# A change to a kernel

A Trainium2 kernel in Tile for eight cores. Each change is traced through the code before it is run; then its result is given, and at the end why.

## The inputs

From the reference program:

~~~python
D_MODEL = 1024
BATCH = 1
SEQ = 512
DEPTH = 1
MIX_WIDTH = D_MODEL
CONV_WIDTH = D_MODEL // 2
CONV_GROUPS = 8
CONV_GROUP_DIM = CONV_WIDTH // CONV_GROUPS
CONV_KSIZE = 31
GMLP_WIDTH = MIX_WIDTH - CONV_WIDTH
GMLP_HEADS = 8
GMLP_HEAD_DIM = GMLP_WIDTH // GMLP_HEADS
CHUNK = 128
N_GROUPS = 4
EXPERTS_PER_GROUP = 8
N_EXPERTS = N_GROUPS * EXPERTS_PER_GROUP
TOP_K_INNER = 2
D_EXPERT = D_MODEL // 4
N_MOD = 6
EPS = 1e-6
kernel_name = "hybrid_conv_gmlp_hmoe_block"
_drawn_inputs = setup_float32
def setup_float32(seed: int = 0) -> dict:
    key = jax.random.key(0)
    ks = jax.random.split(key, 24)
    f32 = jnp.float32
    L, D = DEPTH, D_MODEL
    n = lambda k, shape, s: jax.random.normal(k, shape, f32) * s
    return {
        "x": n(ks[0], (BATCH, SEQ, D), 1.0),
        "c": n(ks[1], (BATCH, D), 1.0),
        "w_ada": n(ks[2], (L, D, N_MOD * D), 0.5 * D ** -0.5),
        "b_ada": n(ks[3], (L, N_MOD * D), 0.01),
        "g_mix": 1.0 + n(ks[4], (L, D), 0.02),
        "w_in": n(ks[5], (L, D, 2 * MIX_WIDTH), D ** -0.5),
        "conv_w": n(ks[6], (L, CONV_KSIZE, CONV_WIDTH), CONV_KSIZE ** -0.5),
        "conv_b": n(ks[7], (L, CONV_WIDTH), 0.01),
        "conv_ln_g": 1.0 + n(ks[8], (L, CONV_GROUPS, CONV_GROUP_DIM), 0.02),
        "conv_ln_b": n(ks[9], (L, CONV_GROUPS, CONV_GROUP_DIM), 0.01),
        "sgu_ln_g": 1.0 + n(ks[10], (L, GMLP_HEADS, GMLP_HEAD_DIM), 0.02),
        "sgu_ln_b": n(ks[11], (L, GMLP_HEADS, GMLP_HEAD_DIM), 0.01),
        "sgu_w": n(ks[12], (L, GMLP_HEADS, CHUNK, CHUNK), CHUNK ** -0.5),
        "sgu_b": 1.0 + n(ks[13], (L, GMLP_HEADS, CHUNK), 0.1),
        "w_out": n(ks[14], (L, MIX_WIDTH, D), MIX_WIDTH ** -0.5),
        "g_ffn": 1.0 + n(ks[15], (L, D), 0.02),
        "w_coarse": n(ks[16], (L, D, N_GROUPS), D ** -0.5),
        "b_coarse": n(ks[17], (L, N_GROUPS), 0.01),
        "w_fine": n(ks[18], (L, N_GROUPS, D, EXPERTS_PER_GROUP), D ** -0.5),
        "b_fine": n(ks[19], (L, N_GROUPS, EXPERTS_PER_GROUP), 0.01),
        "w_gate": n(ks[20], (L, N_EXPERTS, D, D_EXPERT), D ** -0.5),
        "w_up": n(ks[21], (L, N_EXPERTS, D, D_EXPERT), D ** -0.5),
        "w_down": n(ks[22], (L, N_EXPERTS, D_EXPERT, D), D_EXPERT ** -0.5),
        "g_final": 1.0 + n(ks[23], (D,), 0.02),
    }
def setup_float32(seed=0):
    import zlib
    import numpy as np
    out = dict(_drawn_inputs(seed))
    spreads = {}
    factors = {'b_ada': 4.465,
     'g_mix': 7.957,
     'conv_b': 8.0,
     'conv_ln_g': 8.0,
     'conv_ln_b': 64.0,
     'sgu_ln_g': 8.0,
     'sgu_ln_b': 8.0,
     'sgu_b': 3.194,
     'g_ffn': 5.961,
     'b_coarse': 8.0,
     'b_fine': 8.0,
     'g_final': 8.541}
    for name, (base, spread) in spreads.items():
        noise = np.random.default_rng([zlib.crc32(name.encode()), seed]).standard_normal(out[name].shape)
        drawn = base * np.exp(spread * noise) if base else spread * noise
        out[name] = __import__('jax').numpy.asarray(drawn.astype(out[name].dtype))
    for name, factor in factors.items():
        out[name] = (out[name] * factor).astype(out[name].dtype)
    return out
def setup_inputs():
    return {k: jnp.asarray(v).astype(jnp.bfloat16) for k, v in setup_float32(0).items()}
~~~

## The kernel

This version passes the check below.

~~~python
from concourse import mybir
import concourse.bass as bass
F32 = mybir.dt.float32
BF = mybir.dt.bfloat16
F16 = mybir.dt.float16
ALU = mybir.AluOpType
ACT = mybir.ActivationFunctionType
AX = mybir.AxisListType
GROUPS = [list(range(8))]
ALL8 = ("core_a", "core_b", "hbm")
EPS = 1e-6
W = 96
WIN = (0, 32, 128, 160)
CAP = 64
FULL = 128
WIDE = 1.3359375
def input_shard_spec():
    return {
        "c": (None, ALL8),
        "w_ada": (None, ALL8, None),
        "conv_w": (None, None, ALL8),
        "conv_b": (None, ALL8),
        "conv_ln_g": (None, ALL8, None),
        "conv_ln_b": (None, ALL8, None),
        "sgu_ln_g": (None, ALL8, None),
        "sgu_ln_b": (None, ALL8, None),
        "sgu_w": (None, ALL8, None, None),
        "sgu_b": (None, ALL8, None),
    }
def kernel(tc, ins, outs):
    nc = tc.nc
    with tc.sbuf_pool(name="sb", bufs=1) as P, tc.psum_pool(name="ps", bufs=8) as PP:
        with tc.manual_schedule(engines={mybir.EngineType.PE, mybir.EngineType.Activation, mybir.EngineType.DVE, mybir.EngineType.SP}):
            body(tc, nc, P, PP, ins, outs)
def body(tc, nc, P, PP, ins, outs):
    V, A, T, G, SP = nc.vector, nc.scalar, nc.tensor, nc.gpsimd, nc.sync
    def ps(shape, dt=F32):
        return PP.tile(shape, dt, name="ps", tag="p")
    def exchange(dst, src, stream, **pattern):
        with tc.collective(replica_groups=GROUPS, shared_outs=[dst], sems=1, stream=stream) as cc:
            (r,) = cc.sems
            inc = cc.remote_dma_broadcast_einops(dst, src, remote_sem=r, **pattern)
            cc.wait_inc(r, inc, acquire=[dst])
    def after(later, first):
        tc.add_manual_dep(later.ins, first.ins.name, mybir.DependencyInfo(mybir.DependencyClass.Sync, mybir.DependencyReason.DATA), reason="order")
    c_sb = P.tile([128, 1], BF, name="c_sb")
    SP.dma_start(out=c_sb[:], in_=ins["c"][0].unsqueeze(1))
    ada = P.tile([128, 6144], BF, name="ada", tag="t4")
    SP.dma_start(out=ada[:, 0:2048], in_=ins["w_ada"][0, :, 0:2048])
    stA = P.tile([128, 128], BF, name="stA")
    A.dma_start(out=stA[0:48, :], in_=ins["b_ada"][0].rearrange("(a b) -> a b", b=128))
    A.dma_start(out=stA[48:56, :], in_=ins["g_mix"][0].rearrange("(a b) -> a b", b=128))
    x_sb = P.tile([128, 4, 1024], BF, name="x_sb", tag="t1")
    xv = ins["x"][0].rearrange("(a p) d -> p a d", p=128)
    for h in range(2):
        SP.dma_start(out=x_sb[:, 2 * h:2 * h + 2, :], in_=xv[:, 2 * h:2 * h + 2, :])
    identf = P.tile([128, 128], F32, name="identf")
    V.memset(identf[:], 1.0)
    G.affine_select(out=identf[:], in_=identf[:], pattern=[[1, 128]], compare_op=ALU.is_equal, fill=0.0, base=0, channel_multiplier=-1)
    stB = P.tile([128, 128], BF, name="stB")
    V.memset(stB[:], 0.0)
    G.dma_start(out=stB[0:31, 0:64], in_=ins["conv_w"][0])
    sw = P.tile([128, 128], BF, name="sw")
    G.dma_start(out=sw[:], in_=ins["sgu_w"][0, 0])
    betab = P.tile([128, 64], BF, name="betab")
    G.dma_start(out=betab[:], in_=ins["sgu_ln_b"][0, 0].partition_broadcast(128))
    sb_row = P.tile([1, 128], BF, name="sb_row")
    G.dma_start(out=sb_row[:], in_=ins["sgu_b"][0])
    cb_row = P.tile([1, 64], BF, name="cb_row")
    G.dma_start(out=cb_row[:], in_=ins["conv_b"][0:1, :])
    G.dma_start(out=stB[31:32, 0:64], in_=ins["conv_ln_g"][0])
    G.dma_start(out=stB[32:33, 0:64], in_=ins["conv_ln_b"][0])
    G.dma_start(out=stB[31:32, 64:128], in_=ins["sgu_ln_g"][0])
    stC = P.tile([8, 128], BF, name="stC")
    brow = P.tile([1, 36], BF, name="brow")
    gfr = P.tile([64, 1024], BF, name="gfr")
    sg = P.tile([128, 1], F32, name="sg")
    A.activation(sg[:], c_sb[:], ACT.Sigmoid)
    A.dma_start(out=stC[:], in_=ins["g_ffn"][0].rearrange("(a b) -> a b", b=128))
    A.dma_start(out=brow[:, 0:4], in_=ins["b_coarse"][0:1, :])
    A.dma_start(out=brow[:, 4:36], in_=ins["b_fine"][0:1].rearrange("o g e -> o (g e)"))
    ones = P.tile([128, 128], BF, name="ones")
    V.memset(ones[:], 1.0)
    wz = P.tile([128, 512], BF, name="wz")
    V.memset(wz[:], 0.0)
    def warm(n):
        p = ps([128, 512])
        for i in range(n):
            T.matmul(p[:], lhsT=wz[:, 0:128], rhs=wz[:], start=True, stop=True)
    warm(8)
    mhalf = P.tile([128, 4], F32, name="mhalf")
    V.memset(mhalf[:], -0.5)
    ident = P.tile([128, 128], BF, name="ident")
    V.tensor_copy(out=ident[:], in_=identf[:])
    ca = P.tile([128, 1], F32, name="ca")
    V.tensor_tensor(out=ca[:], in0=sg[:], in1=c_sb[:], op=ALU.mult)
    chl = P.tile([128, 2], BF, name="chl")
    V.tensor_copy(out=chl[:, 0:1], in_=ca[:])
    V.tensor_tensor(out=chl[:, 1:2], in0=ca[:], in1=chl[:, 0:1], op=ALU.subtract)
    stp = ps([128, 56], BF)
    T.transpose(stp[:], stA[0:56, :], ident[0:56, 0:56])
    cols1 = P.tile([128, 56], F32, name="cols1")
    V.tensor_copy(out=cols1[:], in_=stp[:])
    ident16 = P.tile([128, 128], F16, name="ident16")
    V.tensor_copy(out=ident16[:], in_=identf[:])
    ident2 = P.tile([128, 64], F32, name="ident2")
    V.tensor_tensor(out=ident2[:], in0=identf[:, 0:64], in1=identf[:, 64:128], op=ALU.add)
    def partial_mm(lo, n, name):
        p = ps([128, n, 2])
        for m in range(n):
            T.matmul(p[:, m, :], lhsT=ada[:, (lo + m) * 128:(lo + m + 1) * 128], rhs=chl[:], start=True, stop=True)
        return p
    def partial_send(p, n, name, stream):
        mine = P.tile([128, n], F32, name=name + "_mine")
        red = V.tensor_reduce(out=mine[:], in_=p[:], axis=AX.X, op=ALU.add)
        every = P.tile([128, 8, n], F32, name=name + "_every")
        exchange(every[:], mine[:], stream, repeat="R p m -> S p R m")
        return every, red
    def partial_sum(every, lo, n, name):
        mod = P.tile([128, n], F32, name=name)
        V.tensor_reduce(out=mod[:], in_=every[:].rearrange("p r m -> p m r"), axis=AX.X, op=ALU.add)
        V.tensor_tensor(out=mod[:], in0=mod[:], in1=cols1[:, lo:lo + n], op=ALU.add)
        return mod
    pmod1 = partial_mm(0, 16, "mod1")
    every1, red1 = partial_send(pmod1, 16, "mod1", "s0")
    pid = SP.partition_id()
    vpid = V.partition_id()
    wi = P.tile([128, 8, 4, 64], BF, name="wi", tag="u0")
    wiv = ins["w_in"][0].rearrange("(k p) (s c) -> p k s c", p=128, s=4)
    for slot, s in ((0, 0), (1, 1), (2, 3), (3, 2)):
        d = SP.dma_start(out=wi[:, :, slot, :], in_=wiv[:, :, s, bass.ds(pid * 64, 64)])
        if slot == 1:
            after(d, red1)
    SP.dma_start(out=ada[:, 2048:6144], in_=ins["w_ada"][0, :, 2048:6144])
    wrb = P.tile([128, 8, 36], BF, name="wrb")
    wo = P.tile([128, 8, 1024], BF, name="wo", tag="wo")
    wg = P.tile([128, 4, 8, 256], BF, name="wg")
    wu = P.tile([128, 4, 8, 256], BF, name="wu")
    wd = P.tile([128, 4, 2, 1024], BF, name="wd")
    SP.dma_start(out=wrb[:, :, 0:4], in_=ins["w_coarse"][0].rearrange("(k p) g -> p k g", p=128))
    for g in range(4):
        SP.dma_start(out=wrb[:, :, 4 + 8 * g:12 + 8 * g], in_=ins["w_fine"][0, g].rearrange("(k p) e -> p k e", p=128))
    wo_d, ex_d = [], []
    SP.dma_start(out=gfr[:], in_=ins["g_final"][:].partition_broadcast(64))
    for h in range(2):
        wo_d.append(SP.dma_start(out=wo[64 * h:64 * h + 64], in_=ins["w_out"][0, 512 * h:512 * h + 512].rearrange("(r p) n -> p r n", p=64)))
    for e in range(4):
        ex_d.append(SP.dma_start(out=wg[:, e], in_=ins["w_gate"][0, bass.ds(pid + 8 * e, 1)].rearrange("e (k p) f -> p (e k) f", p=128)))
        ex_d.append(SP.dma_start(out=wu[:, e], in_=ins["w_up"][0, bass.ds(pid + 8 * e, 1)].rearrange("e (k p) f -> p (e k) f", p=128)))
        ex_d.append(SP.dma_start(out=wd[:, e], in_=ins["w_down"][0, bass.ds(pid + 8 * e, 1)].rearrange("e (k p) f -> p (e k) f", p=128)))
    xT = P.tile([128, 8, 512], BF, name="xT", tag="t2")
    ssx = P.tile([128, 4], F32, name="ssx")
    junk = P.tile([128, 2, 1024], BF, name="junk", tag="u1")
    def xsq(a, eng):
        if eng is A:
            A.activation(junk[:, 0, :], x_sb[:, a, :], ACT.Square, accum_out=ssx[:, a:a + 1])
        else:
            eng.scalar_tensor_tensor(out=junk[:, 1, :], in0=x_sb[:, a, :], scalar=1.0, in1=x_sb[:, a, :], op0=ALU.mult, op1=ALU.mult, accum_out=ssx[:, a:a + 1])
    vx = P.tile([128, 4], F32, name="vx")
    rsx = P.tile([128, 4], F32, name="rsx")
    rsb = P.tile([128, 512], F32, name="rsb")
    def xT_half(h):
        for kk in range(2):
            p = ps([128, 4, 256], BF)
            for j in range(4):
                for a in range(2):
                    T.transpose(p[:, j, a * 128:(a + 1) * 128], x_sb[:, 2 * h + a, (4 * kk + j) * 128:(4 * kk + j + 1) * 128], ident[:])
            if kk:
                A.copy(xT[:, 4 * kk:4 * kk + 4, h * 256:(h + 1) * 256], p[:])
            else:
                V.tensor_copy(out=xT[:, 4 * kk:4 * kk + 4, h * 256:(h + 1) * 256], in_=p[:])
    def x_rs(h):
        c = slice(2 * h, 2 * h + 2)
        V.tensor_scalar(vx[:, c], ssx[:, c], 1.0 / 1024, EPS, op0=ALU.mult, op1=ALU.add)
        G.tensor_tensor(out=rsx[:, c], in0=vx[:, c], in1=mhalf[:, 0:2], op=ALU.pow)
    def x_rsb(h):
        prb = ps([128, 256])
        for a in range(2):
            T.matmul(prb[:, a * 128:(a + 1) * 128], lhsT=rsx[:, 2 * h + a:2 * h + a + 1].to_broadcast([128, 128]), rhs=identf[:], start=True, stop=True)
        A.copy(rsb[:, 256 * h:256 * h + 256], prb[:])
    xsq(0, A)
    warm(2)
    xT_half(0)
    warm(4)
    xsq(1, V)
    xsq(2, A)
    xT_half(1)
    warm(4)
    x_rs(0)
    mod1 = partial_sum(every1, 0, 16, "mod1")
    s1 = P.tile([128, 8], F32, name="s1")
    V.scalar_tensor_tensor(out=s1[:], in0=mod1[:, 8:16], scalar=1.0, in1=cols1[:, 48:56], op0=ALU.add, op1=ALU.mult)
    sh1 = P.tile([128, 8, 2], BF, name="sh1")
    V.tensor_copy(out=sh1[:, :, 0], in_=mod1[:, 0:8])
    V.tensor_tensor(out=sh1[:, :, 1], in0=mod1[:, 0:8], in1=sh1[:, :, 0], op=ALU.subtract)
    whl = P.tile([128, 8, 2, 256], BF, name="whl", tag="t3")
    wiF = wi[:].rearrange("p k s c -> p k (s c)")
    cz = P.tile([128, 2], F32, name="cz")
    def w_hi(eng, t, k):
        cs = slice(t * 128, (t + 1) * 128)
        if eng is A:
            A.activation(whl[:, k, 0, cs], wiF[:, k, cs], ACT.Copy, scale=s1[:, k:k + 1])
        else:
            V.tensor_scalar(whl[:, k, 0, cs], wiF[:, k, cs], s1[:, k:k + 1], None, op0=ALU.mult)
    def w_lo(eng, t, k):
        cs = slice(t * 128, (t + 1) * 128)
        eng.scalar_tensor_tensor(out=whl[:, k, 1, cs], in0=wiF[:, k, cs], scalar=s1[:, k:k + 1], in1=whl[:, k, 0, cs], op0=ALU.mult, op1=ALU.subtract)
    def w_lo_pool(t):
        cs = slice(t * 128, (t + 1) * 128)
        tmp = P.tile([128, 3, 128], F32, name=f"wtmp{t}")
        G.tensor_tensor(out=tmp[:], in0=wiF[:, 5:8, cs], in1=s1[:, 5:8].unsqueeze(2).to_broadcast([128, 3, 128]), op=ALU.mult)
        G.tensor_tensor(out=whl[:, 5:8, 1, cs], in0=tmp[:], in1=whl[:, 5:8, 0, cs], op=ALU.subtract)
    w_hi(V, 0, 5)
    w_hi(V, 0, 0)
    for k in range(5):
        if k < 4:
            w_hi(V, 0, k + 1)
        w_lo(V, 0, k)
    w_hi(A, 0, 6)
    w_hi(A, 0, 7)
    w_lo_pool(0)
    def zc(t):
        pc = ps([128, 2])
        for k in range(8):
            T.matmul(pc[:], lhsT=wiF[:, k, t * 128:(t + 1) * 128], rhs=sh1[:, k, :], start=(k == 0), stop=(k == 7))
        return pc
    def zmm(t, h):
        p = ps([128, 256])
        for k in range(8):
            for hl in range(2):
                T.matmul(p[:], lhsT=whl[:, k, hl, t * 128:(t + 1) * 128], rhs=xT[:, k, 256 * h:256 * h + 256], start=(k == 0 and hl == 0), stop=(k == 7 and hl == 1))
        return p
    yc = P.tile([128, 544], F16, name="yc")
    V.memset(yc[:, 0:30], 0.0)
    sgm = P.tile([64, 512], F32, name="sgm")
    gvu = P.tile([128, 512], F32, name="gvu")
    z1 = P.tile([128, 512], F32, name="z1")
    z2 = P.tile([128, 512], F32, name="z2")
    def z1_ev(h, p):
        s = slice(256 * h, 256 * h + 256)
        V.tensor_tensor(out=z1[:, s], in0=p[:], in1=rsb[:, s], op=ALU.mult)
        A.activation(sgm[:, s], z1[64:128, s], ACT.Sigmoid, bias=cz[64:128, 0:1])
    def yc_ev(h):
        s = slice(256 * h, 256 * h + 256)
        V.scalar_tensor_tensor(out=yc[0:64, 30 + 256 * h:286 + 256 * h], in0=z1[0:64, s], scalar=cz[0:64, 0:1], in1=sgm[:, s], op0=ALU.add, op1=ALU.mult)
        V.tensor_copy(out=yc[64:128, 29 + 256 * h:285 + 256 * h], in_=yc[0:64, 30 + 256 * h:286 + 256 * h])
    def z2_ev(h, p):
        s = slice(256 * h, 256 * h + 256)
        V.tensor_tensor(out=z2[:, s], in0=p[:], in1=rsb[:, s], op=ALU.mult)
        A.activation(gvu[:, s], z2[:, s], ACT.Gelu_apprx_tanh, bias=cz[:, 1:2])
    pc = zc(0)
    x_rsb(0)
    xsq(3, A)
    p1a = zmm(0, 0)
    V.tensor_reduce(out=cz[:, 0:1], in_=pc[:], axis=AX.X, op=ALU.add)
    x_rs(1)
    for k in range(8):
        w_hi(A, 1, k)
    swm = P.tile([128, 128], BF, name="swm")
    G.affine_select(out=swm[:], in_=sw[:], pattern=[[-1, 128]], compare_op=ALU.is_ge, fill=0.0, base=0, channel_multiplier=1)
    V.tensor_copy(out=stB[0:31, 64:128], in_=stB[0:31, 0:64])
    stq = ps([128, 56], BF)
    T.transpose(stq[:, 0:40], stB[0:40, :], ident[0:40, 0:40])
    T.transpose(stq[:, 40:48], stC[:], ident[0:8, 0:8])
    pw = ps([128, 128], BF)
    T.transpose(pw[:], swm[:], ident[:])
    cols2 = P.tile([128, 48], F32, name="cols2")
    V.tensor_copy(out=cols2[:], in_=stq[:, 0:48])
    wt = P.tile([128, 16], F32, name="wt")
    V.memset(wt[:], 0.0)
    V.tensor_copy(out=wt[0:64, :], in_=cols2[0:64, 0:31:2])
    V.tensor_copy(out=wt[64:128, 0:15], in_=cols2[64:128, 1:31:2])
    dg = P.tile([128, 16, 64], BF, name="dg")
    G.tensor_tensor(out=dg[:], in0=ident2[:].unsqueeze(1).to_broadcast([128, 16, 64]), in1=wt[:].unsqueeze(2).to_broadcast([128, 16, 64]), op=ALU.mult)
    swT = P.tile([128, 128], BF, name="swT")
    V.tensor_copy(out=swT[:], in_=pw[:])
    z1_ev(0, p1a)
    p1b = zmm(0, 1)
    for k in range(5):
        w_lo(V, 1, k)
    w_lo_pool(1)
    yc_ev(0)
    x_rsb(1)
    z1_ev(1, p1b)
    yc_ev(1)
    pb2 = ps([128, 128])
    T.matmul(pb2[64:128, :], lhsT=betab[:], rhs=swT[:], start=True, stop=False)
    T.matmul(pb2[64:128, :], lhsT=ones[0:1, 0:64], rhs=sb_row[:], start=False, stop=True)
    b2 = P.tile([128, 128], F32, name="b2")
    V.tensor_copy(out=b2[64:128], in_=pb2[64:128])
    def group_norm(p, out, nm, act=False):
        st = P.tile([128, 2, 6], F32, name="bnst" + nm)
        mv = P.tile([128, 2, 2], F32, name="bnmv" + nm)
        for a in range(2):
            V.bn_stats(out=st[:, a, :], in_=p[:, a, :])
        for a in range(2):
            V.bn_aggr(out=mv[:, a, :], in_=st[:, a, :])
        ve = P.tile([128, 2], F32, name="bnve" + nm)
        V.tensor_scalar(ve[:], mv[:, :, 1], EPS, None, op0=ALU.add)
        rs = P.tile([128, 2], F32, name="bnrs" + nm)
        G.tensor_tensor(out=rs[:], in0=ve[:], in1=mhalf[:, 0:2], op=ALU.pow)
        if act:
            nb = P.tile([128, 2], F32, name="bnnb" + nm)
        def apply():
            if act:
                V.scalar_tensor_tensor(out=nb[:], in0=mv[:, :, 0], scalar=-1.0, in1=rs[:], op0=ALU.mult, op1=ALU.mult)
            for a in range(2):
                if act:
                    A.activation(out[:, a, :], p[:, a, :], ACT.Identity, bias=nb[:, a:a + 1], scale=rs[:, a:a + 1])
                else:
                    V.tensor_scalar(out[:, a, :], p[:, a, :], mv[:, a, 0:1], rs[:, a:a + 1], op0=ALU.subtract, op1=ALU.mult)
        return apply
    yT = P.tile([128, 512], F32, name="yT")
    ysend = P.tile([128, 8, 2, 64], BF, name="ysend")
    vh = P.tile([128, 4, 64], F16, name="vh")
    mx = P.tile([128, 4, 128], F32, name="mx")
    ch = P.tile([128, 4, 64], F32, name="ch")
    def v_norm(h):
        pv = ps([128, 2, 64])
        for a in range(2):
            T.transpose(pv[:, a, :], gvu[0:64, (2 * h + a) * 128:(2 * h + a + 1) * 128], identf[0:64, 0:64])
        return group_norm(pv, vh[:, 2 * h:2 * h + 2, :], f"v{h}")
    def conv(h):
        pcv = ps([128, 2, 64])
        for a_ in range(2):
            a = 2 * h + a_
            T.matmul(pcv[:, a_, :], lhsT=ones[0:1, :], rhs=cb_row[:], start=True, stop=False)
            for i in range(16):
                T.matmul(pcv[:, a_, :], lhsT=yc[:, a * 128 + 2 * i:a * 128 + 2 * i + 128] if i < 15 else yc[0:64, a * 128 + 30:a * 128 + 158],
                         rhs=dg[:, i, :] if i < 15 else dg[0:64, 15, :], start=False, stop=(i == 15))
        return pcv
    def sgu(h):
        s = slice(256 * h, 256 * h + 256)
        pm = ps([128, 2, 128])
        for a in range(2):
            T.matmul(pm[64:128, a, :], lhsT=vh[:, 2 * h + a, :], rhs=swT[:], start=True, stop=True)
        V.scalar_tensor_tensor(out=mx[64:128, 2 * h:2 * h + 2], in0=pm[64:128], scalar=cols2[64:128, 31:32],
                               in1=b2[64:128].unsqueeze(1).to_broadcast([64, 2, 128]), op0=ALU.mult, op1=ALU.add)
        V.tensor_tensor(out=yT[64:128, s], in0=mx[64:128, 2 * h:2 * h + 2].rearrange("p a t -> p (a t)"), in1=gvu[64:128, s], op=ALU.mult)
        yTv = yT[64:128, s].rearrange("p (s q) -> p s q", s=4)
        hi, lo = ysend[64:128, 4 * h:4 * h + 4, 0, :], ysend[64:128, 4 * h:4 * h + 4, 1, :]
        A.copy(hi, yTv)
        return lambda: V.tensor_tensor(out=lo, in0=yTv, in1=hi, op=ALU.subtract)
    def conv_out(h):
        s = slice(256 * h, 256 * h + 256)
        pct = ps([128, 256])
        for a in range(2):
            T.transpose(pct[0:64, a * 128:(a + 1) * 128], ch[:, 2 * h + a, :], identf[:])
        yTv = yT[0:64, s].rearrange("p (s q) -> p s q", s=4)
        hi, lo = ysend[0:64, 4 * h:4 * h + 4, 0, :], ysend[0:64, 4 * h:4 * h + 4, 1, :]
        A.activation(hi, pct[0:64].rearrange("p (s q) -> p s q", s=4), ACT.Silu, bias=cols2[0:64, 32:33], scale=cols2[0:64, 31:32])
        A.activation(yT[0:64, s], pct[0:64], ACT.Silu, bias=cols2[0:64, 32:33], scale=cols2[0:64, 31:32])
        return lambda: V.tensor_tensor(out=lo, in0=yTv, in1=hi, op=ALU.subtract)
    pc0 = conv(0)
    pc = zc(1)
    p2a = zmm(1, 0)
    V.tensor_reduce(out=cz[:, 1:2], in_=pc[:], axis=AX.X, op=ALU.add)
    ap_c0 = group_norm(pc0, ch[:, 0:2, :], "c0", True)
    pmod2 = partial_mm(16, 32, "mod2")
    z2_ev(0, p2a)
    ap_c0()
    p2b = zmm(1, 1)
    every2, red2 = partial_send(pmod2, 32, "mod2", "s6")
    after(wo_d[1], red2)
    ap_v0 = v_norm(0)
    z2_ev(1, p2b)
    pre = P.tile([128, 1], F32, name="pre")
    A.activation(pre[:], mhalf[:, 0:1], ACT.Silu)
    pc1 = conv(1)
    ap_v0()
    ap_v1 = v_norm(1)
    lo_c0 = conv_out(0)
    ap_c1 = group_norm(pc1, ch[:, 2:4, :], "c1", True)
    ap_v1()
    warm(4)
    ap_c1()
    lo_s0 = sgu(0)
    lo_s1 = sgu(1)
    lo_c1 = conv_out(1)
    lo_c0()
    lo_s0()
    lo_s1()
    mod2 = partial_sum(every2, 16, 32, "mod2")
    s2 = P.tile([128, 8], F32, name="s2")
    V.scalar_tensor_tensor(out=s2[:], in0=mod2[:, 16:24], scalar=1.0, in1=cols2[:, 40:48], op0=ALU.add, op1=ALU.mult)
    sh2 = mod2[:, 8:16]
    g12 = P.tile([128, 8], F32, name="g12")
    V.tensor_tensor(out=g12[:], in0=mod2[:, 0:8], in1=s2[:], op=ALU.mult)
    wr = P.tile([128, 8, 36], F32, name="wr")
    V.tensor_copy(out=wr[:], in_=wrb[:])
    onesf = P.tile([1, 64], F32, name="onesf")
    V.memset(onesf[:], 1.0)
    browf = P.tile([1, 36], F32, name="browf")
    V.tensor_copy(out=browf[:], in_=brow[:])
    lo_c1()
    prc = ps([64, 36])
    for k in range(8):
        T.matmul(prc[:], lhsT=mod2[:, 8 + k:9 + k].to_broadcast([128, 64]), rhs=wr[:, k, :], start=(k == 0), stop=False)
    T.matmul(prc[:], lhsT=onesf[:], rhs=browf[:], start=False, stop=True)
    yr = P.tile([128, 8, 2, 64], BF, name="yr")
    exchange(yr[:], ysend[:], "s1", rearrange="R p S h q -> S p R h q")
    xTo = P.tile([128, 8, 64], F32, name="xTo")
    V.tensor_copy(out=xTo[:], in_=xT[:, :, bass.ds(vpid * 64, 64)])
    xs2 = P.tile([128, 8, 64], F32, name="xs2")
    V.tensor_tensor(out=xs2[:], in0=xTo[:], in1=s2[:].unsqueeze(2).to_broadcast([128, 8, 64]), op=ALU.mult)
    warm(4)
    rc = P.tile([64, 36], F32, name="rc")
    V.tensor_copy(out=rc[:], in_=prc[:])
    tri = P.tile([128, 128], BF, name="tri")
    G.memset(tri[:], 1.0)
    G.affine_select(out=tri[:], in_=tri[:], pattern=[[1, 128]], compare_op=ALU.is_ge, fill=0.0, base=0, channel_multiplier=-1)
    iota16 = P.tile([128, 256], F16, name="iota16")
    G.iota(iota16[:], pattern=[[1, 256]], base=1, channel_multiplier=0, allow_small_or_imprecise_dtypes=True)
    iotap = P.tile([128, 2], F32, name="iotap")
    G.iota(iotap[:], pattern=[[128, 2]], base=1, channel_multiplier=1, allow_small_or_imprecise_dtypes=True)
    gcst = P.tile([128, 4, 4], F32, name="gcst")
    sgn = P.tile([128, 4, 4], F32, name="sgn")
    rks = P.tile([128, 4, 5], F32, name="rks")
    V.memset(rks[:], -float(CAP))
    rnd = P.tile([128, 1], F32, name="rnd")
    V.memset(rnd[:], -float(CAP))
    steps = P.tile([128, 7], F32, name="steps")
    for k in range(7):
        V.memset(steps[:, k:k + 1], WIDE * CAP * (k + 1) + 0.5)
    for g, b in enumerate((0.0, 129.0, 128.0, 257.0)):
        V.memset(gcst[:, :, g:g + 1], b)
        V.memset(sgn[:, :, g:g + 1], -1.0 if g % 2 else 1.0)
    hd = P.tile([128, 4, 2, 128], BF, name="hd")
    V.memset(hd[:], 0.0)
    selq = P.tile([128, 16], F32, name="selq")
    V.tensor_reduce(out=selq[:], in_=identf[:].rearrange("p (r q) -> p q r", q=16), axis=AX.X, op=ALU.add)
    sel = P.tile([128, 4, 64], BF, name="sel")
    V.memset(sel[:], 0.0)
    for i in range(4):
        V.tensor_copy(out=sel[:, i, i:64:4], in_=selq[:])
    x1 = P.tile([128, 8, 64], F32, name="x1")
    at = P.tile([128, 8, 64], F32, name="at")
    ab = P.tile([128, 8, 64], BF, name="ab")
    al = P.tile([128, 4, 64], BF, name="al")
    sq = P.tile([128, 8, 64], BF, name="sq")
    hh = P.tile([128, 2, 4, 512], BF, name="hh")
    pss = ps([64, 1])
    pl = ps([64, 36])
    def wout(h):
        for j in range(4):
            if h and j == 2:
                post(0)()
            m = 4 * h + j
            pm = ps([128, 64])[:]
            for r in range(8):
                for hl in range(2):
                    mm = T.matmul(pm, lhsT=wo[:, r, m * 128:(m + 1) * 128], rhs=yr[:, r, hl, :], start=(r == 0 and hl == 0), stop=(r == 7 and hl == 1))
                    if m == 0 and r == 0 and hl == 0:
                        first = mm
            V.scalar_tensor_tensor(out=x1[:, m, :], in0=pm, scalar=mod2[:, m:m + 1], in1=xTo[:, m, :], op0=ALU.mult, op1=ALU.add)
            V.scalar_tensor_tensor(out=at[:, m, :], in0=pm, scalar=g12[:, m:m + 1], in1=xs2[:, m, :], op0=ALU.mult, op1=ALU.add)
            if m == 3:
                A.activation(sq[:, 0:4], x1[:, 0:4], ACT.Square)
                A.copy(ab[:, 0:4], at[:, 0:4])
                G.tensor_tensor(out=al[:], in0=at[:, 0:4], in1=ab[:, 0:4], op=ALU.subtract)
            if m == 6:
                A.activation(sq[:, 4:7], x1[:, 4:7], ACT.Square)
            if m == 7:
                A.activation(sq[:, 7], x1[:, 7], ACT.Square)
                A.copy(ab[:, 4:8], at[:, 4:8])
        return first if h == 0 else None
    def plmm(k):
        T.matmul(pl[:], lhsT=at[:, k, :], rhs=wr[:, k, :], start=False, stop=(k == 7))
    def post(h):
        ha = P.tile([64, 512], BF, name=f"ha{h}")
        if h:
            for k in range(4):
                T.matmul(pl[:], lhsT=ab[:, k, :], rhs=wrb[:, k, :], start=(k == 0), stop=False)
                T.matmul(pl[:], lhsT=al[:, k, :], rhs=wrb[:, k, :], start=False, stop=False)
            plmm(4)
            plmm(5)
            for k in range(8):
                T.matmul(pss[:], lhsT=sq[:, k, :], rhs=ones[:, 0:1], start=(k == 0), stop=(k == 7))
            plmm(6)
            plmm(7)
        p = ps([64, 512], BF)
        for j in range(4):
            T.transpose(p[:, j * 128:(j + 1) * 128], ab[:, 4 * h + j, :], ident[:])
        A.copy(ha[:], p[:])
        return lambda: exchange(hh[:, h], ha[:], f"h{h}", repeat="R (q i) d -> S (R q) i d", sizes=dict(i=4))
    first_wo = wout(0)
    wout(1)
    send_h1 = post(1)
    def small(n, name):
        return P.tile([64, n], F32, name=name)
    ve2 = small(1, "ve2")
    ve2_i = V.tensor_scalar(ve2[:], pss[:], 1.0 / 1024, EPS, op0=ALU.mult, op1=ALU.add)
    gt = P.tile([64, 8, 5], F32, name="gt")
    rs2 = small(1, "rs2")
    G.tensor_tensor(out=rs2[:], in0=ve2[:], in1=mhalf[0:64, 0:1], op=ALU.pow)
    V.tensor_copy(out=gt[:, :, 4], in_=rs2[:].to_broadcast([64, 8]))
    L = P.tile([64, 36], F32, name="L")
    V.scalar_tensor_tensor(out=L[:], in0=pl[:], scalar=rs2[:], in1=rc[:], op0=ALU.mult, op1=ALU.add)
    cm = small(1, "cm")
    V.tensor_reduce(out=cm[:], in_=L[:, 0:4], axis=AX.X, op=ALU.max)
    oh = small(4, "oh")
    oh_i = V.tensor_scalar(oh[:], L[:, 0:4], cm[:], None, op0=ALU.is_equal)
    fm = P.tile([64, 8, 4], F32, name="fm")
    V.tensor_tensor(out=fm[:], in0=L[:, 4:36].rearrange("p (g e) -> p e g", g=4), in1=oh[:].unsqueeze(1).to_broadcast([64, 8, 4]), op=ALU.mult)
    fs = small(8, "fs")
    V.tensor_reduce(out=fs[:], in_=fm[:], axis=AX.X, op=ALU.add)
    top = small(8, "top")
    V.max(out=top[:], in_=fs[:])
    msk = small(8, "msk")
    V.tensor_scalar(msk[:], fs[:], top[:, 1:2], None, op0=ALU.is_ge)
    gt_i = V.tensor_tensor(out=gt[:, :, 0:4], in0=msk[:].unsqueeze(2).to_broadcast([64, 8, 4]), in1=oh[:].unsqueeze(1).to_broadcast([64, 8, 4]), op=ALU.mult)
    gr = P.tile([128, 4, 5], F32, name="gr")
    exchange(gr[:], gt[:], "s3", rearrange="R (q i) S g -> S (R q) i g", sizes=dict(i=4))
    send_h1()
    irs = small(1, "irs")
    V.tensor_tensor(out=irs[:], in0=ve2[:], in1=rs2[:], op=ALU.mult)
    cd = small(4, "cd")
    V.tensor_scalar(cd[:], L[:, 0:4], cm[:], None, op0=ALU.subtract)
    ct = small(4, "ct")
    A.activation(ct[:], cd[:], ACT.Tanh, scale=0.5)
    d21 = small(1, "d21")
    V.tensor_tensor(out=d21[:], in0=top[:, 1:2], in1=top[:, 0:1], op=ALU.subtract)
    t21 = small(1, "t21")
    A.activation(t21[:], d21[:], ACT.Tanh, scale=0.5)
    num = small(4, "num")
    V.tensor_scalar(num[:], ct[:], 1.0, None, op0=ALU.add)
    den = small(4, "den")
    V.tensor_scalar(den[:], ct[:], -1.0, 1.0, op0=ALU.mult, op1=ALU.add)
    V.reciprocal(den[:], den[:])
    sm = small(1, "sm")
    V.scalar_tensor_tensor(out=num[:], in0=num[:], scalar=1.0, in1=den[:], op0=ALU.mult, op1=ALU.mult, accum_out=sm[:])
    for d in ex_d[4:6]:
        after(d, first_wo)
    for d in ex_d[6:8]:
        after(d, gt_i)
    pg = small(1, "pg")
    ph = small(1, "ph")
    w12 = small(2, "w12")
    ia = small(8, "ia")
    ib = small(8, "ib")
    gt2 = P.tile([64, 8, 4], F32, name="gt2")
    mks = P.tile([128, 4, 4], BF, name="mks")
    mk_i = V.tensor_tensor(out=mks[:], in0=gr[:, :, 0:4], in1=sgn[:], op=ALU.mult)
    V.tensor_scalar(ph[:], t21[:], 0.5, 0.5, op0=ALU.mult, op1=ALU.add)
    V.reciprocal(pg[:], sm[:])
    V.tensor_scalar(pg[:], pg[:], irs[:], None, op0=ALU.mult)
    cnt6 = P.tile([128, 4, 6], BF, name="cnt6")
    G.tensor_tensor(out=cnt6[:, :, 0:2], in0=gr[:, :, 0:4:2], in1=gr[:, :, 1:4:2], op=ALU.add)
    G.tensor_scalar(cnt6[:, :, 2:6], gr[:, :, 0:4], WIDE, None, op0=ALU.mult)
    g2row = P.tile([128, 1024], F32, name="g2row", tag="g2")
    for h in range(2):
        p = ps([128, 512])
        for j in range(4):
            T.matmul(p[:, j * 128:(j + 1) * 128], lhsT=mod2[:, 24 + 4 * h + j:25 + 4 * h + j].to_broadcast([128, 128]), rhs=identf[:], start=True, stop=True)
        A.copy(g2row[:, h * 512:(h + 1) * 512], p[:])
    x1h = P.tile([64, 1024], BF, name="x1h")
    x1l = P.tile([64, 1024], BF, name="x1l")
    x1f = P.tile([64, 1024], F32, name="x1f", tag="xg")
    for h in range(2):
        p = ps([64, 512])
        for j in range(4):
            T.transpose(p[:, j * 128:(j + 1) * 128], x1[:, 4 * h + j, :], identf[:])
        A.copy(x1h[:, h * 512:(h + 1) * 512], p[:])
        A.copy(x1f[:, h * 512:(h + 1) * 512], p[:])
    warm(1)
    pc2 = ps([128, 22])
    pr = pc2[:, 0:16].rearrange("p (i g) -> p i g", i=4)
    pcn = pc2[:, 16:22]
    T.matmul(pr, lhsT=tri[:], rhs=mks[:], start=True, stop=False)
    for i in range(3):
        T.matmul(pr[:, i + 1:4, :], lhsT=ones[:], rhs=mks[:, i:i + 1, :].to_broadcast([128, 3 - i, 4]), start=False, stop=(i == 2))
    for i in range(4):
        T.matmul(pcn, lhsT=ones[:], rhs=cnt6[:, i, :], start=(i == 0), stop=(i == 3))
    rg = P.tile([128, 4, 4], F32, name="rg")
    V.tensor_tensor(out=rg[:], in0=pr, in1=gcst[:], op=ALU.add)
    V.tensor_tensor(out=rks[:, :, 0:4], in0=pr, in1=mks[:], op=ALU.mult)
    mxc = P.tile([128, 1], F32, name="mxc")
    V.tensor_reduce(out=mxc[:], in_=pcn, axis=AX.X, op=ALU.max)
    V.tensor_tensor(out=rg[:], in0=rg[:], in1=gr[:, :, 0:4], op=ALU.mult)
    rk = P.tile([128, 4], F32, name="rk")
    V.tensor_reduce(out=rk[:], in_=rks[:], axis=AX.X, op=ALU.add)
    V.tensor_tensor(out=w12[:, 1:2], in0=pg[:], in1=ph[:], op=ALU.mult)
    lim = P.tile([128, 1], F32, name="lim")
    V.tensor_scalar(lim[:], mxc[:], FULL + 0.5, 1024.0, op0=ALU.is_le, op1=ALU.mult)
    pos = P.tile([128, 4], F32, name="pos")
    V.tensor_reduce(out=pos[:], in_=rg[:], axis=AX.X, op=ALU.add)
    V.tensor_tensor(out=w12[:, 0:1], in0=pg[:], in1=w12[:, 1:2], op=ALU.subtract)
    rsl = P.tile([128, 4], F32, name="rsl")
    V.scalar_tensor_tensor(out=rsl[:], in0=rk[:], scalar=lim[:], in1=gr[:, :, 4], op0=ALU.is_le, op1=ALU.mult)
    S = P.tile([128, 4, 256], F16, name="S")
    V.tensor_scalar(ia[:], fs[:], top[:, 1:2], w12[:, 0:1], op0=ALU.is_gt, op1=ALU.mult)
    V.tensor_scalar(ib[:], fs[:], top[:, 1:2], w12[:, 1:2], op0=ALU.is_equal, op1=ALU.mult)
    for i in range(4):
        V.tensor_scalar(S[:, i, :], iota16[:], pos[:, i:i + 1], rsl[:, i:i + 1], op0=ALU.is_equal, op1=ALU.mult)
        if i == 0:
            V.tensor_tensor(out=ia[:], in0=ia[:], in1=ib[:], op=ALU.add)
        if i == 1:
            gt2_i = V.tensor_tensor(out=gt2[:], in0=ia[:].unsqueeze(2).to_broadcast([64, 8, 4]), in1=oh[:].unsqueeze(1).to_broadcast([64, 8, 4]), op=ALU.mult)
    for d in ex_d[8:]:
        after(d, gt2_i)
    pos16 = P.tile([128, 4], F16, name="pos16")
    V.scalar_tensor_tensor(out=pos16[:], in0=rk[:], scalar=lim[:], in1=pos[:], op0=ALU.is_le, op1=ALU.mult)
    gg = P.tile([128, 4, 4], F32, name="gg")
    exchange(gg[:], gt2[:], "s4", rearrange="R (q i) S g -> S (R q) i g", sizes=dict(i=4))
    after(G.tensor_tensor(out=x1l[:], in0=x1f[:], in1=x1h[:], op=ALU.subtract), gt2_i)
    X = P.tile([128, 8, 256], BF, name="X", tag="t1")
    def dispatch(between=None):
        for mg in range(2):
            pp = [ps([128, 256]) for _ in range(4)]
            for i, j in [(a, b) for a in range(4) for b in range(4)] if mg == 0 else [(a, b) for b in range(4) for a in range(4)]:
                T.matmul(pp[j][:], lhsT=hh[:, mg, i, j * 128:(j + 1) * 128], rhs=S[:, i, :], start=(i == 0), stop=(i == 3))
            for j in range(4):
                m = 4 * mg + j
                if j % 2:
                    A.activation(X[:, m, :], pp[j][:], ACT.Identity, bias=sh2[:, m:m + 1])
                else:
                    V.tensor_scalar(X[:, m, :], pp[j][:], sh2[:, m:m + 1], None, op0=ALU.add)
            if mg == 0 and between:
                between()
    more = P.tile([128, 1], F32, name="more")
    more_i = P.tile([128, 1], mybir.dt.int32, name="more_i")
    bigc = P.tile([128, 1], F32, name="bigc")
    over = P.tile([128, 7], F32, name="over")
    gr16 = P.tile([128, 4, 4], F16, name="gr16")
    def between():
        V.tensor_reduce(out=bigc[:], in_=pcn[:, 2:6], axis=AX.X, op=ALU.max)
        V.tensor_scalar(over[:], steps[:], bigc[:], None, op0=ALU.is_lt)
        V.tensor_reduce(out=more[:], in_=over[:], axis=AX.X, op=ALU.add)
        V.scalar_tensor_tensor(out=more[:], in0=lim[:], scalar=1.0, in1=more[:], op0=ALU.is_lt, op1=ALU.mult)
        V.tensor_copy(out=gr16[:], in_=gg[:])
    dispatch(between)
    mores = P.tile([128, 8, 1], F32, name="mores")
    exchange(mores[:], more[:], "s5", repeat="R p m -> S p R m")
    yeh = [P.tile([128, 2, 512], BF, name=f"ye{h}", tag=t) for h, t in ((0, "t2"), (1, "ye1"))]
    spare = P.tile([128, 8, 1024], BF, name="spare", tag="wo")
    def gate_up(e):
        p = ps([128, 4, W])
        for t in range(4):
            w = wg if t < 2 else wu
            for k in range(8):
                T.matmul(p[:, t, :], lhsT=w[:, e, k, (t % 2) * 128:(t % 2 + 1) * 128], rhs=X[:, k, WIN[e]:WIN[e] + W], start=(k == 0), stop=(k == 7))
        return p
    sls = [P.tile([128, 2, W], F32, name=f"sl{e}") for e in range(4)]
    ugs = [P.tile([128, 2, W], F32, name=f"ug{e}") for e in range(4)]
    def hidden(e, p):
        sl, ug = sls[e], ugs[e]
        A.activation(sl[:], p[:, 0:2, :], ACT.Silu)
        V.tensor_tensor(out=ug[:], in0=p[:, 2:4, :], in1=grow[:, e:e + 1, :].to_broadcast([128, 2, W]), op=ALU.mult)
        o = WIN[e] % 128
        V.tensor_tensor(out=hd[:, e, :, o:o + W], in0=ug[:], in1=sl[:], op=ALU.mult)
    def down(ye):
        for h, cc in ((0, 0), (0, 1), (1, 0), (1, 1)):
            p = ps([128, 512])
            for j in range(4):
                e, f = 2 * cc + j // 2, j % 2
                T.matmul(p[:], lhsT=hd[:, e, f, :], rhs=wd[:, e, f, h * 512:(h + 1) * 512], start=(j == 0), stop=(j == 3))
            V.tensor_tensor(out=ye[h][:, cc, :], in0=p[:], in1=g2row[:, h * 512:(h + 1) * 512], op=ALU.mult)
    grow = P.tile([128, 4, W], F32, name="grow")
    ST = P.tile([128, 2, 512], BF, name="ST")
    def experts(ST, ye):
        pgr = ps([128, 4, W])
        for e in range(4):
            for i in range(4):
                T.matmul(pgr[:, e, :], lhsT=gr16[:, i, e:e + 1].to_broadcast([128, 128]), rhs=S[:, i, WIN[e]:WIN[e] + W], start=(i == 0), stop=(i == 3))
        A.copy(grow[:], pgr[:])
        pe = gate_up(0)
        ppb = ps([128, 512])
        for i in range(4):
            T.matmul(ppb[:, i * 128:(i + 1) * 128], lhsT=pos16[:, i:i + 1].to_broadcast([128, 128]), rhs=ident16[:], start=True, stop=True)
        for cc in range(2):
            V.tensor_scalar(ST[:, cc, :], ppb[:], iotap[:, cc:cc + 1], None, op0=ALU.is_equal)
        hidden(0, pe)
        for e in range(1, 4):
            hidden(e, gate_up(e))
        down(ye)
    experts(ST[:], yeh)
    V.tensor_reduce(out=more_i[:], in_=mores[:].rearrange("p r m -> p (r m)"), axis=AX.X, op=ALU.max)
    yo = P.tile([128, 2, 4, 512], BF, name="yo", tag="t3")
    yss = [P.tile([128, 4, 512], BF, name=f"ys{h}", tag=f"u{h}") for h in range(2)]
    def combine(h, ys, ST, ye, add):
        pp = [ps([128, 512]) for _ in range(4)]
        if add:
            for i in range(4):
                T.matmul(pp[i][:], lhsT=ident[:], rhs=ys[:, i, :], start=True, stop=False)
        for cc in range(2):
            for i in range(4):
                T.matmul(pp[i][:], lhsT=ST[:, cc, i * 128:(i + 1) * 128], rhs=ye[h][:, cc, :], start=(cc == 0 and not add), stop=(cc == 1))
        for i in range(4):
            p = pp[i]
            if i % 2 == h:
                A.copy(ys[:, i, :], p[:])
            else:
                V.tensor_copy(out=ys[:, i, :], in_=p[:])
    for h in range(2):
        combine(h, yss[h][:], ST[:], yeh, False)
        exchange(yo[:, h], yss[h][:], f"y{h}", rearrange="R (S q) i d -> S (R q) i d", sizes=dict(q=16))
    def owner_sum(h, yo):
        p = ps([64, 512])
        T.matmul(p[:], lhsT=ident[0:64, 0:64], rhs=x1h[:, h * 512:(h + 1) * 512], start=True, stop=False)
        T.matmul(p[:], lhsT=ident[0:64, 0:64], rhs=x1l[:, h * 512:(h + 1) * 512], start=False, stop=False)
        for i in range(4):
            T.matmul(p[:], lhsT=sel[:, i, :], rhs=yo[:, h, i, :], start=False, stop=(i == 3))
        return p
    rounds = nc.values_load(more_i[0:1, 0:1], min_val=0, max_val=7, skip_runtime_bounds_check_because="a sum of seven comparisons is within 0 and 7")
    ysx = spare[:, 0:4, :].rearrange("p (h a) (b d) -> p h (a b) d", h=2, b=2)
    yox = spare[:, 4:8, :].rearrange("p (h a) (b d) -> p h (a b) d", h=2, b=2)
    with tc.If(rounds):
        V.memset(spare[:, 0:4, :], 0.0)
        with tc.For_i(0, rounds) as _:
            sg4 = P.tile([128, 4], F32, name="sg4")
            b4 = P.tile([128, 4], F32, name="b4")
            V.tensor_reduce(out=sg4[:], in_=mks[:], axis=AX.X, op=ALU.add)
            V.tensor_tensor(out=rg[:], in0=gr[:, :, 0:4], in1=gcst[:], op=ALU.mult)
            V.tensor_reduce(out=b4[:], in_=rg[:], axis=AX.X, op=ALU.add)
            V.tensor_scalar(rnd[:], rnd[:], float(CAP), None, op0=ALU.add)
            t4 = P.tile([128, 4], F32, name="t4")
            V.tensor_scalar(t4[:], rk[:], rnd[:], None, op0=ALU.subtract)
            v4 = P.tile([128, 4], F32, name="v4")
            V.tensor_scalar(v4[:], t4[:], 1.0, None, op0=ALU.is_ge)
            V.scalar_tensor_tensor(out=v4[:], in0=t4[:], scalar=float(CAP), in1=v4[:], op0=ALU.is_le, op1=ALU.mult)
            V.scalar_tensor_tensor(out=v4[:], in0=lim[:].to_broadcast([128, 4]), scalar=1.0, in1=v4[:], op0=ALU.is_lt, op1=ALU.mult)
            V.tensor_tensor(out=pos[:], in0=t4[:], in1=sg4[:], op=ALU.mult)
            V.tensor_tensor(out=pos[:], in0=pos[:], in1=b4[:], op=ALU.add)
            V.tensor_tensor(out=pos[:], in0=pos[:], in1=v4[:], op=ALU.mult)
            for i in range(4):
                V.tensor_scalar(S[:, i, :], iota16[:], pos[:, i:i + 1], gr[:, i, 4:5], op0=ALU.is_equal, op1=ALU.mult)
            V.tensor_copy(out=pos16[:], in_=pos[:])
            dispatch()
            experts(ST[:], yeh)
            combine(0, ysx[:, 0], ST[:], yeh, True)
            combine(1, ysx[:, 1], ST[:], yeh, True)
        exchange(spare[:, 4:8, :].rearrange("p a d -> p (a d)"), spare[:, 0:4, :].rearrange("p a d -> p (a d)"), "yx", rearrange="R (S q) f -> S (R q) f", sizes=dict(q=16))
        for h in range(2):
            hs = slice(h * 512, (h + 1) * 512)
            p = owner_sum(h, yox)
            V.tensor_copy(out=x1f[:, hs], in_=p[:])
            V.tensor_copy(out=x1h[:, hs], in_=x1f[:, hs])
            V.tensor_tensor(out=x1l[:, hs], in0=x1f[:, hs], in1=x1h[:, hs], op=ALU.subtract)
    og = P.tile([128, 2, 4, 512], BF, name="og", tag="t4")
    ov = outs[0][0].rearrange("(p i) d -> p i d", i=4)
    xg = P.tile([64, 1024], F32, name="xg", tag="xg")
    fo = P.tile([64, 1024], BF, name="fo")
    ss = P.tile([64, 2], F32, name="ss")
    jk = P.tile([64, 512], BF, name="jk")
    for h in range(2):
        hs = slice(h * 512, (h + 1) * 512)
        p = owner_sum(h, yo)
        A.activation(jk[:], p[:], ACT.Square, accum_out=ss[:, h:h + 1])
        if h == 0:
            V.tensor_tensor(out=xg[:, hs], in0=p[:], in1=gfr[:, hs], op=ALU.mult)
    s3 = small(1, "s3")
    V.tensor_tensor(out=s3[:], in0=ss[:, 0:1], in1=ss[:, 1:2], op=ALU.add)
    V.tensor_scalar(s3[:], s3[:], 1.0 / 1024, EPS, op0=ALU.mult, op1=ALU.add)
    rs3 = small(1, "rs3")
    G.tensor_tensor(out=rs3[:], in0=s3[:], in1=mhalf[0:64, 0:1], op=ALU.pow)
    V.tensor_tensor(out=xg[:, 512:1024], in0=p[:], in1=gfr[:, 512:1024], op=ALU.mult)
    V.tensor_scalar(fo[:, 0:512], xg[:, 0:512], rs3[:], None, op0=ALU.mult)
    A.activation(fo[:, 512:1024], xg[:, 512:1024], ACT.Copy, scale=rs3[:])
    for h in range(2):
        exchange(og[:, h], fo[:, h * 512:(h + 1) * 512], f"o{h}", repeat="R (q i) d -> S (R q) i d", sizes=dict(i=4))
        SP.dma_start(out=ov[:, :, h * 512:(h + 1) * 512], in_=og[:, h])
~~~

## The check

Each version is built for the chip and then run in the instruction-level simulator with its race detector on. The run must end, and the outputs must be finite and agree with the reference within bounds. A version can fail by a data race, a semaphore race, a deadlock, NaN or inf, wrong values, a read of memory that it has not written, or a refusal by the build. The simulator fills memory that was never written with NaN and refuses most reads of bytes that still belong to an earlier tile. Tile gives a tile its slot at its first write; tiles of one tag take their slots in the order in which the code first writes them, while other ready work may be reordered; a deadlock over slots is found when the kernel is built.

## Change 1, to the kernel above

~~~diff
--- before.py
+++ after.py
@@ -694,13 +694,36 @@
     for h in range(2):
         combine(h, yss[h][:], ST[:], yeh, False)
         exchange(yo[:, h], yss[h][:], f"y{h}", rearrange="R (S q) i d -> S (R q) i d", sizes=dict(q=16))
-    def owner_sum(h, yo):
-        p = ps([64, 512])
-        T.matmul(p[:], lhsT=ident[0:64, 0:64], rhs=x1h[:, h * 512:(h + 1) * 512], start=True, stop=False)
-        T.matmul(p[:], lhsT=ident[0:64, 0:64], rhs=x1l[:, h * 512:(h + 1) * 512], start=False, stop=False)
-        for i in range(4):
-            T.matmul(p[:], lhsT=sel[:, i, :], rhs=yo[:, h, i, :], start=False, stop=(i == 3))
-        return p
+    og = P.tile([128, 2, 4, 512], BF, name="og", tag="t4")
+    ov = outs[0][0].rearrange("(p i) d -> p i d", i=4)
+    xg = P.tile([64, 1024], F32, name="xg", tag="xg")
+    fo = P.tile([64, 1024], BF, name="fo")
+    ss = P.tile([64, 2], F32, name="ss")
+    jk = P.tile([64, 512], BF, name="jk")
+    s3 = small(1, "s3")
+    rs3 = small(1, "rs3")
+    def finish(parts, stream):
+        for h in range(2):
+            hs = slice(h * 512, (h + 1) * 512)
+            p = ps([64, 512])
+            T.matmul(p[:], lhsT=ident[0:64, 0:64], rhs=x1h[:, hs], start=True, stop=False)
+            T.matmul(p[:], lhsT=ident[0:64, 0:64], rhs=x1l[:, hs], start=False, stop=False)
+            for y in parts:
+                for i in range(4):
+                    T.matmul(p[:], lhsT=sel[:, i, :], rhs=y[:, h, i, :], start=False, stop=(i == 3 and y is parts[-1]))
+            A.activation(jk[:], p[:], ACT.Square, accum_out=ss[:, h:h + 1])
+            if h == 0:
+                V.tensor_tensor(out=xg[:, hs], in0=p[:], in1=gfr[:, hs], op=ALU.mult)
+        V.tensor_tensor(out=s3[:], in0=ss[:, 0:1], in1=ss[:, 1:2], op=ALU.add)
+        V.tensor_scalar(s3[:], s3[:], 1.0 / 1024, EPS, op0=ALU.mult, op1=ALU.add)
+        G.tensor_tensor(out=rs3[:], in0=s3[:], in1=mhalf[0:64, 0:1], op=ALU.pow)
+        V.tensor_tensor(out=xg[:, 512:1024], in0=p[:], in1=gfr[:, 512:1024], op=ALU.mult)
+        V.tensor_scalar(fo[:, 0:512], xg[:, 0:512], rs3[:], None, op0=ALU.mult)
+        A.activation(fo[:, 512:1024], xg[:, 512:1024], ACT.Copy, scale=rs3[:])
+        for h in range(2):
+            exchange(og[:, h], fo[:, h * 512:(h + 1) * 512], f"{stream}{h}", repeat="R (q i) d -> S (R q) i d", sizes=dict(i=4))
+            SP.dma_start(out=ov[:, :, h * 512:(h + 1) * 512], in_=og[:, h])
+    finish([yo], "o")
     rounds = nc.values_load(more_i[0:1, 0:1], min_val=0, max_val=7, skip_runtime_bounds_check_because="a sum of seven comparisons is within 0 and 7")
     ysx = spare[:, 0:4, :].rearrange("p (h a) (b d) -> p h (a b) d", h=2, b=2)
     yox = spare[:, 4:8, :].rearrange("p (h a) (b d) -> p h (a b) d", h=2, b=2)
@@ -730,32 +753,4 @@
             combine(0, ysx[:, 0], ST[:], yeh, True)
             combine(1, ysx[:, 1], ST[:], yeh, True)
         exchange(spare[:, 4:8, :].rearrange("p a d -> p (a d)"), spare[:, 0:4, :].rearrange("p a d -> p (a d)"), "yx", rearrange="R (S q) f -> S (R q) f", sizes=dict(q=16))
-        for h in range(2):
-            hs = slice(h * 512, (h + 1) * 512)
-            p = owner_sum(h, yox)
-            V.tensor_copy(out=x1f[:, hs], in_=p[:])
-            V.tensor_copy(out=x1h[:, hs], in_=x1f[:, hs])
-            V.tensor_tensor(out=x1l[:, hs], in0=x1f[:, hs], in1=x1h[:, hs], op=ALU.subtract)
-    og = P.tile([128, 2, 4, 512], BF, name="og", tag="t4")
-    ov = outs[0][0].rearrange("(p i) d -> p i d", i=4)
-    xg = P.tile([64, 1024], F32, name="xg", tag="xg")
-    fo = P.tile([64, 1024], BF, name="fo")
-    ss = P.tile([64, 2], F32, name="ss")
-    jk = P.tile([64, 512], BF, name="jk")
-    for h in range(2):
-        hs = slice(h * 512, (h + 1) * 512)
-        p = owner_sum(h, yo)
-        A.activation(jk[:], p[:], ACT.Square, accum_out=ss[:, h:h + 1])
-        if h == 0:
-            V.tensor_tensor(out=xg[:, hs], in0=p[:], in1=gfr[:, hs], op=ALU.mult)
-    s3 = small(1, "s3")
-    V.tensor_tensor(out=s3[:], in0=ss[:, 0:1], in1=ss[:, 1:2], op=ALU.add)
-    V.tensor_scalar(s3[:], s3[:], 1.0 / 1024, EPS, op0=ALU.mult, op1=ALU.add)
-    rs3 = small(1, "rs3")
-    G.tensor_tensor(out=rs3[:], in0=s3[:], in1=mhalf[0:64, 0:1], op=ALU.pow)
-    V.tensor_tensor(out=xg[:, 512:1024], in0=p[:], in1=gfr[:, 512:1024], op=ALU.mult)
-    V.tensor_scalar(fo[:, 0:512], xg[:, 0:512], rs3[:], None, op0=ALU.mult)
-    A.activation(fo[:, 512:1024], xg[:, 512:1024], ACT.Copy, scale=rs3[:])
-    for h in range(2):
-        exchange(og[:, h], fo[:, h * 512:(h + 1) * 512], f"o{h}", repeat="R (q i) d -> S (R q) i d", sizes=dict(i=4))
-        SP.dma_start(out=ov[:, :, h * 512:(h + 1) * 512], in_=og[:, h])
+        finish([yo, yox], "x")
~~~

### Trace

1. The diff, hunk by hunk.
   - Hunk 1 removes `owner_sum` and moves `og` (tag t4), `ov`, `xg` (tag xg), `fo`, `ss`, `jk`, `s3`, `rs3` above `values_load`.
   - It adds `finish(parts, stream)`: one PSUM bank per half, the sum, the norm, the scaling, an exchange into `og[:, h]` and an output DMA.
   - It calls `finish([yo], "o")` before `rounds` is loaded.
   - Hunk 2 removes, inside `tc.If(rounds)`, the folding of `yox` into `x1f`, `x1h`, `x1l`, and all the closing code after the If.
   - It adds `finish([yo, yox], "x")` inside the If, after the `yx` exchange. Streams x0 and x1 are new.

2. Accumulation in the first call. With h=0, `p` takes `x1h` (start=True), `x1l`, then four `sel` matmuls on `yo[:, 0, i, :]`. The stop flag is set at i=3, since `y is parts[-1]` holds for the only part. h=1 repeats this on a second tile. The list equals the old `owner_sum(h, yo)`. After the loop `p` is the h=1 tile, which `V.tensor_tensor(out=xg[:, 512:1024], in0=p[:], ...)` needs. Values are those of the old tail with rounds = 0.

3. Second call. Ten matmuls go into a [64, 512] fp32 tile of 2048 bytes, one bank: `x1h`, `x1l`, four of `yo`, four of `yox`. Stop falls only on i=3 of `yox`. Does the sum match the old code? It formed x1 + yox, split it again into `x1h` and `x1l`, and added `yo`. The new sum is x1 + yo + yox in fp32, without the second split. `x1h` and `x1l` are no longer altered, so `yox` is counted once. `yox` is a view of `spare[:, 4:8, :]` of shape [128, 2, 4, 512], indexed `[:, h, i, :]` as before. The values agree.

4. Is `yo` intact at the second call? It has tag t3 after `whl`, and no later tile takes t3. The loop body writes `S`, `pos`, `X`, `hd`, `ST`, `yeh`, `grow` and `spare`, among others, and nowhere `yo`. `sel`, `gfr`, `ident` and `mhalf` have no writer there either. `rg`, `rnd` and `rks` are not read by `finish`.

5. Tag xg holds `x1f`, then `xg`, with one buffer. `x1f` is written by `A.copy(x1f...)` and read by the Pool subtraction into `x1l`. The old readers and writers inside the If are gone. `xg` gets its slot at its first write in the first `finish`, after the matmul that reads `x1l`, which itself needs that subtraction. Does any line touch `x1f` afterwards? None is printed, so the slot passes cleanly.

6. Tag t4 holds `ada`, then `og`. The last reads of `ada` are `partial_mm(16, 32, "mod2")`, far earlier on the tensor queue. No slot cycle forms. `spare` keeps its place after `wo` in its tag, and its first write is still the memset in the If. PSUM tiles in `finish` all have readers that come before later allocations, so the eight rotating slots free up; `pcn` was last read in `between`.

7. Reuse of `og`. The second exchange writes remotely into `og[:, h]`, while the first `SP.dma_start(out=ov..., in_=og[:, h])` may still read it on a peer. Can a peer overwrite too soon? `exchange` declares `shared_outs=[dst]`, so the destination is an output of the collective, and a collective's ready signal is what its peers wait for. The local ready signal for x0 depends on the first output DMA's read of `og[:, 0]`. That dependency closes the overwrite.

8. Output written twice. Both DMAs write the same DRAM half. The Trainium skill's DMA page says two DMAs on one queue are not ordered, and only the full completion semaphore shows that data has landed. Here the second DMA reads `og[:, h]` as filled by x0, which could be filled only after the first DMA that read `og[:, h]` had completed. Completion includes its DRAM write. Half 0 and half 1 are disjoint columns. The chain orders the writes, even if no direct edge on `ov` were drawn.

9. Reuse of `fo`. The second `V.tensor_scalar(fo[:, 0:512], ...)` overwrites the source of exchange o0. The receive wait `cc.wait_inc(r, inc, acquire=[dst])` counts incoming data and does not show that outgoing reads are over. The source is however an operand of the broadcast, so the write-after-read edge on tile `fo` is one that Tile derives from its access history. That edge has to wait for the DMA's own completion. This is the most delicate access, and the printed kernel has no other exchange source that is rewritten in place.

10. Other rewritten tiles: `ss`, `s3`, `rs3`, `jk` and `xg`. `ss[:, h:h + 1]` gets `accum_out` again. Does the old sum carry in? `xsq(0, A)` and `xsq(2, A)` give separate row sums on the same engine, so each ACTIVATE starts its own sum. `s3` is fully written before it is scaled in place. Pool computes `rs3` from SBUF operands only, which is legal; the Vector reader waits on a tile dependency.

11. Control flow. `more_i` is the max over `mores` gathered from all eight cores, so all cores take the same branch and collectives x0 and x1 are entered by all or none. `more_i` is written before `values_load`, though the load now follows `finish`. With `rounds` at 0 the first output stands; above 0 the second replaces it. Nothing after the If consumes a tile written only inside it.

12. Legality and space. No new tile or larger shape appears. The streams grow by two names, and each collective asks for one semaphore (`sems=1`). The ACT, DVE, PE and Pool instructions have the same operand memories and dtypes as before. DMA and exchange both touch SBUF or DRAM only.

13. Weighing. The riskiest new access is the second write of `fo` and `og` in the If. It is closed by the tile dependency on the broadcast's source and by the ready signal for `shared_outs=[dst]`. The sums, slots and branch agreement all hold. The forecast is a pass, with a small remainder for a race around `fo` or `og`.

Verdict before the run: it passes the check (chance of passing: 80 in 100).

### Result

The version deadlocked.

~~~text
concourse.bass_interp.DeadlockException: Deadlock detected!
Tile t4_1488 (needed by I-1470, BassTileLoopBlock from kernel.py::732) is waiting for a slot of tag 't4' (without tag= or offset=, a tile's tag is its name) of pool 'sb' (bufs=1); all of that tag's slots are held by og_1419.
If the tiles on a line above must be live at the same time, raise bufs= for their tag or give some of them another tag.
Core 0, ins I-1786, InstRemoteDMABroadcastHostgenTriggerAnt from kernel.py::42 deadlocked waiting for instruction I-1782, InstTensorCopy from kernel.py::691 to complete in instruction I-1786
Core 0, ins I-1786, InstRemoteDMABroadcastHostgenTriggerAnt from kernel.py::42 deadlocked waiting for instruction I-1779, InstTensorCopy from kernel.py::693 to complete in instruction I-1786
Core 0, ins I-1786, InstRemoteDMABroadcastHostgenTriggerAnt from kernel.py::42 deadlocked waiting for instruction I-1760, InstTensorCopy from kernel.py::693 to complete in instruction I-1786
Core 0, ins I-1786, InstRemoteDMABroadcastHostgenTriggerAnt from kernel.py::42 deadlocked waiting for instruction I-1761, InstTensorCopy from kernel.py::691 to complete in instruction I-1786
Core 0, ins I-1787, InstRemoteWaitInc from kernel.py::43 deadlocked waiting for instruction I-1786, InstRemoteDMABroadcast
~~~

## Trying a fix

The message says that t4_1488, needed by the loop block I-1470, waits for the one slot of tag 't4', held by og_1419. Counted from the hunk headers, line 732 is `with tc.For_i(0, rounds) as _:`. Inside it, `t4 = P.tile([128, 4], F32, name="t4")` has no tag, so its name puts it in the tag of `ada` and `og`. Step 6 missed this tile. Before the change the order was `ada`, `t4`, `og`. `finish([yo], "o")` now fills `og` before the loop, and `finish([yo, yox], "x")` uses it after the loop. The loop waits for `og`'s release, which waits for code behind the loop. I-1786, likely the `yx` send, waits for loop copies. A repair can separate the two tags. Renaming the 16-byte tile does so; moving `og` would need 8192 bytes more. No other loop tile's name equals a shared tag.

~~~diff
--- before.py
+++ after.py
@@ -737,5 +737,5 @@
             V.tensor_reduce(out=b4[:], in_=rg[:], axis=AX.X, op=ALU.add)
             V.tensor_scalar(rnd[:], rnd[:], float(CAP), None, op0=ALU.add)
-            t4 = P.tile([128, 4], F32, name="t4")
+            t4 = P.tile([128, 4], F32, name="tk4")
             V.tensor_scalar(t4[:], rk[:], rnd[:], None, op0=ALU.subtract)
             v4 = P.tile([128, 4], F32, name="v4")
~~~

With its own tag `tk4` the loop's tile needs no slot that `og` holds, so tag t4 carries only `ada` and then `og`, and the loop block can start. The cost is 16 bytes per partition before padding, a small addition. What may still show is a race that the deadlock hid: the second writes of `fo`, `og` and the output inside the If, or a limit met by streams x0 and x1. These weigh less than the cure. Chance of passing: 82 in 100.

The patched version passed the check.

The run confirms that a separate tag removes the slot cycle; the patched version was not run on a chip. It does not show whether `rounds` was above 0, so the values of the second `finish` and its rewrites of `fo`, `og` and the output may not have been exercised. The rename cures the fault, adds no order and keeps the whole change. It costs only a slot of its own for a 16-byte tile.

## Why change 1 failed

The rule is the message's own: a tile without `tag=` or `offset=` takes its name as its tag, and with `bufs=1` one tag holds one tile at a time.

What protected these lines before the change was that `og` was first written after the If. The small tile's use was over by then, so the tag's holders had disjoint lives.

On a chip. The build stops while the instructions are being ordered, so no program exists and nothing reaches a chip.

The trace in hindsight. Step 6 went wrong: "Tag t4 holds `ada`, then `og`." It counted only tiles with an explicit `tag="t4"`. Searching the code for each use of the string `t4`, and noting that `og` is now used both before and after the loop, would have shown the third tile.

Step 12 looked only for new tiles; the collision is between two old ones whose order changed. Step 13 repeats the false step when it says that the slots hold.

Step 8 rests on a rule that holds: by the Trainium skill's DMA page, a DMA's full semaphore count shows that its data has landed, so a wait for the first DMA's completion covers its write to DRAM as well as its read of `og`. Step 9 rests the rewrite of `fo` on the dependency that Tile draws from its access history. The patched version keeps both output writes and that rewrite, and the check reported no fault there, though the result does not show that the arm with `rounds` above 0 ran.

To carry over. When a change makes a tile live across a loop or If, list every tile in that pool that shares its tag, counting tiles whose tag is only their name, and check whether any of them is first written inside the block.
